# A change to a kernel

A Trainium2 kernel in Tile. Each change is traced through the code before it is run; then its result is given, and at the end why.

## The inputs

From the reference program:

~~~python
D_MODEL = 1024
BATCH = 1
SEQ = 1024
DEPTH = 1
CHUNK = 64
PLE_DIM = 256
HG_HEADS = 4
HG_DK = 128
HG_DV = (D_MODEL // 2) // HG_HEADS
HG_WIDTH = HG_HEADS * HG_DV
ML_HEADS = 4
ML_DV = (D_MODEL // 2) // ML_HEADS
ML_DQK = ML_DV // 2
ML_WIDTH = ML_HEADS * ML_DV
MIX_WIDTH = HG_WIDTH + ML_WIDTH
CONV_K = 4
D_FF = ((8 * D_MODEL + 3 * 256 - 1) // (3 * 256)) * 256
ALPHA = float((2 * DEPTH) ** 0.25)
BETA = float((8 * DEPTH) ** -0.25)
LN_EPS = 1e-5
RMS_EPS = 1e-6
ML_I_BIAS = -2.0
ML_F_BIAS_LO = 3.0
ML_F_BIAS_HI = 6.0
PROJ_SIZES = (
    HG_HEADS * HG_DK,
    HG_HEADS * HG_DK,
    HG_WIDTH,
    HG_WIDTH,
    ML_HEADS * ML_DQK,
    ML_HEADS * ML_DQK,
    ML_WIDTH,
    ML_WIDTH,
    ML_HEADS,
    ML_HEADS,
)
PROJ_WIDTH = sum(PROJ_SIZES)
kernel_name = "hymba_hgrn2_mlstm_deepnorm_block"
_first_inputs = setup_inputs
_narrow_inputs = setup_inputs
~~~

The reference program's inputs, by name, type and shape:

~~~text
x: float32 [1, 1024, 1024]
p: float32 [1, 1, 1024, 256]
w_in: float32 [1, 1024, 3592]
b_in: float32 [1, 3592]
hg_lb_logits: float32 [2, 512]
ml_conv_w: float32 [1, 4, 512]
ml_conv_b: float32 [1, 512]
hg_norm_g: float32 [1, 512]
ml_norm_g: float32 [1, 512]
w_out: float32 [1, 1024, 1024]
ln1_g: float32 [1, 1024]
ln1_b: float32 [1, 1024]
w_ffn_gate: float32 [1, 1024, 2816]
w_ffn_up: float32 [1, 1024, 2816]
w_ffn_down: float32 [1, 2816, 1024]
ln2_g: float32 [1, 1024]
ln2_b: float32 [1, 1024]
ple_w_proj: float32 [1, 256, 1024]
ple_w_gate: float32 [1, 1024, 1024]
ple_b_gate: float32 [1, 1024]
~~~

## The kernel

This version passes the check below.

~~~python
from contextlib import ExitStack
import numpy as np
import concourse.bass as bass
import concourse.tile as tile
from concourse import mybir
from concourse._compat import with_exitstack
F32 = mybir.dt.float32
F32R = mybir.dt.float32r
U8 = mybir.dt.uint8
AF = mybir.ActivationFunctionType
OP = mybir.AluOpType
AX = mybir.AxisListType
PSUM = bass.MemoryType.PSUM
DRAM = bass.MemoryType.DRAM
P = 128
S = 1024
D = 1024
NC = 8
KT = 8
DFF = 2816
NF = DFF // P
HB = 512
LEVELS = (1, 2, 4, 8, 16, 32, 64)
ALPHA = 2.0 ** 0.25
LN_EPS = 1e-5
RMS_EPS = 1e-6
NEG = -1e30
class Ctx:
    pass
@with_exitstack
def block_kernel(ctx, tc, a, out):
    g = Ctx()
    g.tc, g.nc, g.a, g.out = tc, tc.nc, a, out
    nc = tc.nc
    g.act, g.dve, g.pool, g.pe, g.sp = nc.scalar, nc.vector, nc.gpsimd, nc.tensor, nc.sync
    consts = ctx.enter_context(tc.tile_pool(name="consts", bufs=1))
    dram = ctx.enter_context(tc.tile_pool(name="dram", bufs=1, space=DRAM))
    xt = ctx.enter_context(tc.tile_pool(name="xt", bufs=4))
    mp = ctx.enter_context(tc.tile_pool(name="mp", bufs=16))
    g.hv_d = dram.tile([NC, P, 512], F32, name="hv_d")
    g.mv_d = dram.tile([NC, P, 512], F32, name="mv_d")
    g.mq_d = dram.tile([NC, P, 4, P], F32, name="mq_d")
    g.x1_d = dram.tile([NC, P, D], F32, name="x1_d")
    g.pp_d = dram.tile([NC, P, D], F32, name="pp_d")
    g.h_d = dram.tile([NF, P, S], F32, name="h_d")
    def const(name, p_=consts):
        t = p_.tile(list(a[name].shape), F32, name="c_" + name, bufs=1)
        g.sp.dma_start(t, a[name])
        return t
    def big(name):
        return xt.tile([P, KT, HB], F32R, tag="big", bufs=4, name=name)
    def mtile(name):
        return mp.tile([P, HB], F32, tag="m", bufs=16, name=name)
    def split(hi, lo, raw):
        g.act.copy(hi, raw)
        g.dve.tensor_sub(lo, raw, hi.bitcast(F32))
    def mm3(acc, lhs, rhs, first, last):
        (lh, ll), (rh, rl) = lhs, rhs
        g.pe.matmul(acc, lh, rh, start=first, stop=False)
        g.pe.matmul(acc, lh, rl, start=False, stop=False)
        g.pe.matmul(acc, ll, rh, start=False, stop=last)
    def weights(pool_, width, nraw, nhl):
        def wtile(src, n=1024):
            raw = pool_.tile([P, width], F32, name="wraw", bufs=nraw)
            g.sp.dma_start(raw[:, :n], src)
            hi = pool_.tile([P, width], F32R, name="whi", bufs=nhl)
            lo = pool_.tile([P, width], F32R, name="wlo", bufs=nhl)
            split(hi[:, :n], lo[:, :n], raw[:, :n])
            return hi, lo
        return wtile
    def bcast(nm, p_, n=D):
        t = p_.tile([P, n], F32, name="b_" + nm, bufs=1)
        g.sp.dma_start(t, bass.AP(tensor=a[nm].tensor, offset=a[nm].offset, ap=[[0, P], [1, n]]))
        return t
    g.const, g.big, g.mtile, g.split, g.mm3, g.weights, g.bcast = const, big, mtile, split, mm3, weights, bcast
    g.ident = const("ident")
    g.ln1c = const("ln1c")
    g.m8 = consts.tile([P, 8], F32)
    g.dve.memset(g.m8, -0.5)
    def ln_rows(y, p_):
        st = p_.tile([P, 2, 6], F32, name="st6")
        for s in range(2):
            g.dve.bn_stats(st[:, s], y[:, s * HB:(s + 1) * HB])
        mv = p_.tile([P, 2], F32, name="mvs")
        g.dve.bn_aggr(mv, st)
        ve = p_.tile([P, 1], F32, name="ve")
        g.dve.tensor_scalar(ve, mv[:, 1:2], LN_EPS, None, op0=OP.add)
        rs = p_.tile([P, 1], F32, name="rsd")
        g.pool.tensor_tensor(rs, ve, g.m8[:, :1], op=OP.pow)
        g.dve.tensor_scalar(y, y, mv[:, 0:1], rs, op0=OP.subtract, op1=OP.mult)
    g.ln_rows = ln_rows
    g.mix = {}
    with tc.tile_pool(name="wp", bufs=3) as wp:
        g.wp = wp
        g.wtile = weights(wp, 1056, 2, 3)
        with ExitStack() as es:
            mixers(g, es)
        with ExitStack() as es:
            out_proj(g, es)
    with ExitStack() as es:
        ffn_up(g, es)
    with ExitStack() as es:
        ffn_down(g, es)
def mixers(g, es):
    a, act, dve, pool, pe, sp = g.a, g.act, g.dve, g.pool, g.pe, g.sp
    wtile, mm3, split, mtile = g.wtile, g.mm3, g.split, g.mtile
    ident = g.ident
    kc = es.enter_context(g.tc.tile_pool(name="kc", bufs=1))
    mx = es.enter_context(g.tc.tile_pool(name="mx", bufs=2))
    ps = es.enter_context(g.tc.tile_pool(name="psA", bufs=1, space=PSUM))
    def bank(tag, shape, name):
        return ps.tile(shape, F32, tag=tag, bufs={"ft": 2, "hg": 3, "ml": 3}[tag], name=name)
    xh, xl = [], []
    for b in range(2):
        xh.append(g.big("xh"))
        xl.append(g.big("xl"))
    def load_x(k):
        for b in range(2):
            raw = mtile("xraw")
            act.dma_start(raw, a["xT"][:, k, b * HB:(b + 1) * HB])
            split(xh[b][:, k], xl[b][:, k], raw)
    mvg = [wtile(a["wt0"][:, kk], 1056) for kk in range(2)]
    gts = kc.tile([P, NC, 8], F32)
    accs = [bank(("ft", "ft", "hg", "hg", "hg", "ml", "ml", "ml")[t], [P, 512], f"tok{t}") for t in range(NC)]
    def xs(t, k):
        tt = slice((t % 4) * P, (t % 4 + 1) * P)
        return xh[t // 4][:, k, tt], xl[t // 4][:, k, tt]
    def ws(hl, k, n):
        return tuple(w[:, (k % 4) * n:(k % 4 + 1) * n] for w in hl[k // 4])
    for k in range(KT):
        load_x(k)
        for t in range(NC):
            mm3(accs[t][:, :264], xs(t, k), ws(mvg, k, 264), k == 0, k == KT - 1)
    btok = g.bcast("btok", kc, 1032)
    fbias = g.const("fbias", kc)
    lbl = g.const("lbl", kc)
    convw = g.const("convw", kc)
    convb = g.const("convb", kc)
    normg = g.const("normg", kc)
    causal = g.const("causal", kc)
    eye4 = g.const("eye4", kc)
    def stage(nm):
        return mx.tile([P, HB], F32, name="st", bufs=2)
    def put_tok(c, acc, off, n, dst):
        vs = stage("vs")
        dve.tensor_add(vs[:, :n], acc[:, :n], btok[:, off:off + n])
        if n == 264:
            dve.tensor_copy(gts[:, c], vs[:, 256:264])
        act.dma_start(dst, vs[:, 0:256])
    for t in range(NC):
        put_tok(t, accs[t], 0, 264, g.mv_d[t, :, 0:256])
    def tok_group(nm, off, dst, d0):
        hl = [wtile(a[nm][:, kk], 1024) for kk in range(2)]
        for t in range(NC):
            acc = bank("ft", [P, 512], "ft")
            for k in range(KT):
                mm3(acc[:, :256], xs(t, k), ws(hl, k, 256), k == 0, k == KT - 1)
            put_tok(t, acc, off, 256, dst[t, :, d0:d0 + 256])
    def f_tile(i, evac):
        hi, lo = (t[:, :1024].rearrange("p (k f) -> p k f", k=KT) for t in wtile(a["wf"][i]))
        for b in range(2):
            acc = bank("ft", [P, 512], "ft")
            for k in range(KT):
                mm3(acc, (hi[:, k], lo[:, k]), (xh[b][:, k], xl[b][:, k]), k == 0, k == KT - 1)
            evac(b, acc)
    tok_group("wt1", 264, g.mv_d, 256)
    sm = {}
    for nm in ("ab", "en", "u1", "cr", "lf", "ig"):
        sm[nm] = kc.tile([P, NC, 4], F32, name="gp_" + nm)
    z = gts[:, :, 4:8]
    ab, en, u1, cr = sm["ab"], sm["en"], sm["u1"], sm["cr"]
    dve.scalar_tensor_tensor(ab, z, -1.0, z, op0=OP.mult, op1=OP.max)
    act.activation(en, ab, AF.Exp, scale=-1.0)
    dve.tensor_scalar(u1, en, 1.0, None, op0=OP.add)
    act.activation(ab, u1, AF.Ln)
    dve.scalar_tensor_tensor(cr, u1, -1.0, en, op0=OP.add, op1=OP.subtract)
    dve.reciprocal(u1, u1)
    dve.tensor_mul(cr, cr, u1)
    dve.tensor_sub(ab, ab, cr)
    dve.scalar_tensor_tensor(sm["lf"], z, 0.0, ab, op0=OP.min, op1=OP.subtract)
    dve.tensor_copy(sm["ig"], gts[:, :, 0:4])
    nfb = kc.tile([P, 4], F32)
    dve.tensor_scalar(nfb, fbias[:, 0:4], -1.0, None, op0=OP.mult)
    lb = kc.tile([P, 4], F32)
    omlb = kc.tile([P, 4], F32)
    le = kc.tile([P, 4, 2], F32)
    lm = kc.tile([P, 4], F32)
    dve.tensor_max(lm, lbl[:, :, 0], lbl[:, :, 1])
    for r in range(2):
        dve.tensor_sub(le[:, :, r], lbl[:, :, r], lm)
    act.activation(le, le, AF.Exp)
    dve.tensor_add(lm, le[:, :, 0], le[:, :, 1])
    dve.reciprocal(lm, lm)
    dve.tensor_mul(lb, le[:, :, 0], lm)
    dve.tensor_mul(omlb, le[:, :, 1], lm)
    for j in range(4):
        up = mx.tile([P, 3 + S], F32, name="upad", bufs=1)
        dve.memset(up[:, 0:3], 0.0)
        def conv_evac(b, acc):
            act.activation(up[:, 3 + b * HB:3 + (b + 1) * HB], acc, AF.Identity,
                           bias=fbias[:, 8 + j:9 + j], scale=1.0)
            r = stage("st")
            s0 = b * HB
            dve.tensor_scalar(r, up[:, s0:s0 + HB], convw[:, j, 0:1], convb[:, j:j + 1], op0=OP.mult, op1=OP.add)
            for k in range(1, 4):
                dve.scalar_tensor_tensor(r, up[:, s0 + k:s0 + k + HB], convw[:, j, k:k + 1], r,
                                         op0=OP.mult, op1=OP.add)
            act.activation(r, r, AF.Silu)
            act.dma_start(g.mq_d[4 * b:4 * b + 4, :, j].rearrange("c p t -> p c t"),
                          r.rearrange("p (c t) -> p c t", c=4))
        f_tile(8 + j, conv_evac)
    def staged(nm, n=512):
        t = g.wp.tile([P, 1056], F32, name="wraw", bufs=2)
        sp.dma_start(t[:, :n], a[nm].rearrange("p h t -> p (h t)"))
        return t[:, :n].rearrange("p (h t) -> p h t", t=P)
    sel = kc.tile([P, 2, P], F32R)
    selr = staged("sel")
    dve.tensor_copy(sel, selr[:, 0:2])
    lhsD = [kc.tile([P, P], F32R, name=f"lhsD{i}") for i in range(2)]
    wrow = [kc.tile([P, P], F32R, name=f"wrow{i}") for i in range(2)]
    for i in range(2):
        dve.tensor_copy(lhsD[i], selr[:, 2])
        dve.tensor_copy(wrow[i], selr[:, 3])
    ind = staged("ind")
    rhsD = [kc.tile([P, 4, P], F32R, name="rhsD0")] * 2
    dve.tensor_copy(rhsD[0], ind)
    rcol = [kc.tile([64, P], F32, name=f"rcol{i}") for i in range(2)]
    for i in range(2):
        dve.memset(rcol[i], 0.0)
    lvl = kc.tile([P, 7, 256], U8)
    for l0, l1 in ((0, 4), (4, 7)):
        n = (l1 - l0) * 256
        raw = g.wp.tile([P, 1056], F32, name="wraw", bufs=2)
        rv = raw[:, :n].rearrange("p (l t) -> p l t", t=256)
        sp.dma_start(rv, a["lvl"][:, l0:l1])
        dve.tensor_copy(lvl[:, l0:l1], rv)
    ones_row = kc.tile([4, P], F32)
    dve.memset(ones_row, 1.0)
    Cst = kc.tile([P, 2, 129], F32)
    dve.memset(Cst, 0.0)
    mst = [kc.tile([4, 1], F32, name=f"mst{i}") for i in range(2)]
    dve.memset(mst[0], 0.0)
    mixT = g.mix
    for k in (4, 5, 6, 7, 0, 1, 2, 3):
        for b in range(2):
            mixT[k, b] = mtile(f"mix{k}")
    def rms(tag, views, scale_r):
        sq = mx.tile([P, 4, P], F32, name="sq", bufs=1)
        for sl, v in views:
            act.activation(sq[:, sl], v, AF.Square)
        ss = mx.tile([P, 4], F32, name="ss" + tag)
        dve.tensor_reduce(ss, sq, axis=AX.X, op=OP.add)
        if scale_r is not None:
            dve.tensor_mul(ss, ss, scale_r)
            dve.tensor_mul(ss, ss, scale_r)
        dve.tensor_scalar(ss, ss, 1.0 / P, RMS_EPS, op0=OP.mult, op1=OP.add)
        rs = mx.tile([P, 4], F32, name="rs" + tag)
        pool.tensor_tensor(rs, ss, g.m8[:, :4], op=OP.pow)
        if scale_r is not None:
            dve.tensor_mul(rs, rs, scale_r)
        on = mx.tile([P, 4, P], F32, name="on" + tag, bufs=1)
        for sl, v in views:
            n = len(range(4)[sl])
            dve.tensor_mul(on[:, sl], v, rs[:, sl][:, :, None].to_broadcast([P, n, P]))
        return on
    def mlstm(c):
        i = c % 2
        qk = mx.tile([P, 4, P], F32, name="mqk")
        sp.dma_start(qk, g.mq_d[c])
        v = mx.tile([P, 4, 129], F32, name="mv")
        sp.dma_start(v[:, :, 0:P], g.mv_d[c].rearrange("p (h d) -> p h d", h=4))
        dve.memset(v[:, :, P:P + 1], 1.0)
        pg = bank("ml", [P, 2, P], "pg")
        pe.transpose(pg[0:4, 0], sm["ig"][:, c], ident)
        pe.transpose(pg[0:4, 1], sm["lf"][:, c], ident)
        mprev, mnew = mst[i], mst[1 - i]
        def row(nm, dt=F32, bufs=1):
            return mx.tile([4, P], dt, name=nm, bufs=bufs)
        gg = row("g")
        dve.tensor_tensor_scan(gg, ones_row, pg[0:4, 1], 0.0, op0=OP.mult, op1=OP.add)
        ar = row("ar")
        dve.tensor_sub(ar, pg[0:4, 0], gg)
        M = row("M")
        dve.tensor_tensor_scan(M, ar, ar, mprev, op0=OP.max, op1=OP.max)
        dve.tensor_add(mnew, gg[:, P - 1:P], M[:, P - 1:P])
        nme = mx.tile([4, 1], F32, name="nme")
        dve.tensor_scalar(nme, M[:, P - 1:P], -1.0, None, op0=OP.mult)
        mt = row("mt")
        dve.tensor_add(mt, gg, M)
        act.activation(rcol[i][32:36], mt, AF.Exp, scale=-1.0)
        act.activation(rcol[i][0:4], ar, AF.Exp, bias=nme, scale=1.0)
        wi = row("wi")
        act.activation(wi, M, AF.Exp, bias=mprev, scale=-1.0)
        mh = row("mh", F32R)
        dve.tensor_scalar(mh, M, -1.0, None, op0=OP.mult)
        ml = row("ml")
        dve.scalar_tensor_tensor(ml, M, -1.0, mh.bitcast(F32), op0=OP.mult, op1=OP.subtract)
        eb = eye4[0:4, :, None].to_broadcast([4, 4, P])
        dve.tensor_mul(rhsD[i][0:4], mh.bitcast(F32)[:, None, :].to_broadcast([4, 4, P]), eb)
        dve.tensor_mul(rhsD[i][32:36], ml[:, None, :].to_broadcast([4, 4, P]), eb)
        ah = row("ah", F32R)
        dve.tensor_copy(ah, ar)
        dve.tensor_copy(lhsD[i][64:68], ah.bitcast(F32))
        dve.tensor_sub(lhsD[i][96:100], ar, ah.bitcast(F32))
        wh = row("wh", F32R)
        dve.tensor_copy(wh, wi)
        dve.tensor_copy(wrow[i][0:4], wh.bitcast(F32))
        dve.tensor_sub(wrow[i][32:36], wi, wh.bitcast(F32))
        pc = bank("ml", [P, 64], "pc")
        pe.transpose(pc, rcol[i], ident[0:64, 0:64])
        cols = mx.tile([P, 64], F32, name="cols")
        act.copy(cols, pc)
        pw = bank("ml", [P, 2, P], "pw")
        for p in range(2):
            pe.matmul(pw[:, p], sel[:, p], wrow[i], start=True, stop=True)
        qw = mx.tile([P, 2, P], F32, name="qw", bufs=1)
        dve.scalar_tensor_tensor(qw, qk[:, 0:2], 0.125, pw, op0=OP.mult, op1=OP.mult)
        wold = mx.tile([P, 2], F32, name="wold")
        dve.tensor_copy(wold, pw[:, :, P - 1])
        pd = bank("ml", [P, 4, P], "pd")
        pe.matmul(pd, lhsD[i], rhsD[i], start=True, stop=True)
        E = mx.tile([P, 4, P], F32, name="E")
        dve.tensor_tensor(E, pd, causal[:, None, :].to_broadcast([P, 4, P]), op=OP.min)
        act.activation(E, E, AF.Exp)
        for q in range(2):
            pr = slice(64 * q, 64 * q + 64)
            pq = bank("ml", [P, 2, P], "pq")
            for p in range(2):
                pe.matmul(pq[:, p], qk[pr, 2 + p], qk[pr, p], start=True, stop=True)
            Eq = E[:, q::2]
            dve.scalar_tensor_tensor(Eq, pq, 0.125, Eq, op0=OP.mult, op1=OP.mult)
        pk = bank("ml", [P, 2, P], "pk")
        for p in range(2):
            pe.transpose(pk[:, p], qk[:, 2 + p], ident)
        kws = mx.tile([P, 4, 64], F32, name="kws", bufs=1)
        dve.tensor_mul(kws, pk.rearrange("p a (b d) -> p (a b) d", b=2),
                       cols[:, 0:4, None].to_broadcast([P, 4, 64]))
        views = []
        den = mx.tile([P, 4], F32, name="den")
        for q in range(2):
            pr = slice(64 * q, 64 * q + 64)
            pn = bank("ml", [P, 2, 129], "pn")
            for p in range(2):
                pe.matmul(pn[:, p], E[:, 2 * p + q], v[:, 2 * p + q], start=True, stop=c == 0)
                if c:
                    pe.matmul(pn[:, p], qw[pr, p], Cst[pr, p], start=False, stop=True)
            dn = den[:, q::2]
            dve.tensor_max(dn, pn[:, :, P], cols[:, 32 + q:36:2])
            dve.scalar_tensor_tensor(dn, pn[:, :, P], -1.0, dn, op0=OP.mult, op1=OP.max)
            views.append((slice(q, 4, 2), pn[:, :, 0:P]))
        dve.reciprocal(den, den)
        if c < NC - 1:
            pst = bank("ml", [P, 2, 129], "pst")
            for h in range(4):
                pe.matmul(pst[64 * (h % 2):64 * (h % 2) + 64, h // 2], kws[:, h], v[:, h], start=True, stop=True)
            for p in range(2):
                dve.scalar_tensor_tensor(Cst[:, p], Cst[:, p], wold[:, p:p + 1], pst[:, p], op0=OP.mult, op1=OP.add)
        on = rms("m", views, den)
        pt = bank("ml", [P, 4, P], "pt")
        for h in range(4):
            pe.transpose(pt[:, h], on[:, h], ident)
        tt = slice((c % 4) * P, (c % 4 + 1) * P)
        for h in range(4):
            act.copy(mixT[4 + h, c // 4][:, tt], pt[:, h])
    for c in range(NC):
        mlstm(c)
    def hf_tile(h):
        r = []
        def evac(b, acc):
            f = mx.tile([P, HB], F32, name="f")
            k = mx.tile([P, HB], F32, name="k")
            act.activation(f, acc, AF.Sigmoid, bias=fbias[:, h:h + 1], scale=1.0)
            act.activation(k, acc, AF.Sigmoid, bias=nfb[:, h:h + 1], scale=-1.0)
            dve.tensor_scalar(f, f, omlb[:, h:h + 1], lb[:, h:h + 1], op0=OP.mult, op1=OP.add)
            dve.tensor_scalar(k, k, omlb[:, h:h + 1], None, op0=OP.mult)
            r.append((f, k))
        f_tile(h, evac)
        return r
    def hq_tile(h):
        r = []
        def evac(b, acc):
            q = mx.tile([P, HB], F32, name="q")
            act.activation(q, acc, AF.Silu, bias=fbias[:, 4 + h:5 + h], scale=1.0)
            r.append(q)
        f_tile(4 + h, evac)
        return r
    state = {}
    def hgrn(h, b, q, k, f):
        v = mx.tile([P, 4, P], F32, name="hv")
        sp.dma_start(v, g.hv_d[4 * b:4 * b + 4, :, h * P:(h + 1) * P].rearrange("c p d -> p c d"))
        q, k, f = (t.rearrange("p (c t) -> p c t", c=4) for t in (q, k, f))
        A = mx.tile([P, 4, P], F32, name="A")
        pd = bank("hg", [P, 4, P], "sc")
        for c in range(4):
            pe.matmul(pd[:, c], k[:, c], q[:, c], start=True, stop=True)
        dve.tensor_mul(A, pd, ident[:, None, :].to_broadcast([P, 4, P]))
        dve.tensor_mul(q, q, f)
        tot = f.rearrange("p c t -> p (c t)")
        for li, L in enumerate(LEVELS):
            pd = bank("hg", [P, 4, P], "sc")
            n = 2 * L
            if L == 64:
                for c in range(4):
                    pe.matmul(pd[0:64, c, 0:64], k[:, c, 0:64], q[:, c, 64:128], start=True, stop=True)
                act.copy(A[0:64, :, 64:128], pd[0:64, :, 0:64])
            else:
                for c in range(4):
                    pe.matmul(pd[:, c], k[:, c], q[:, c], start=True, stop=True)
                vw = lambda t: t.rearrange("p h (b n) -> p (h b) n", n=n)[:, :, L:n]
                dve.copy_predicated(vw(A), lvl[:, li].rearrange("p (b l) -> p b l", l=L), vw(pd))
            nb = 256 // L
            tv = tot.rearrange("p (b two) -> p b two", two=2)
            qv = q.rearrange("p h (b n) -> p (h b) n", n=n)[:, :, L:n]
            kv = k.rearrange("p h (b n) -> p (h b) n", n=n)[:, :, 0:L]
            dve.tensor_mul(qv, qv, tv[:, :, 0:1].to_broadcast([P, nb, L]))
            dve.tensor_mul(kv, kv, tv[:, :, 1:2].to_broadcast([P, nb, L]))
            nt = mx.tile([P, nb], F32, name=f"tot{L}", bufs=1 if L < 64 else 2)
            dve.tensor_mul(nt, tv[:, :, 0], tv[:, :, 1])
            tot = nt
        pk = bank("hg", [P, 4, P], "pkt")
        for c in range(4):
            pe.transpose(pk[:, c], k[:, c], ident)
        kt = mx.tile([P, 4, P], F32, name="kt", bufs=1)
        act.copy(kt, pk)
        pst = bank("hg", [P, 4, P], "hst")
        for c in range(4):
            pe.matmul(pst[:, c], kt[:, c], v[:, c], start=True, stop=True)
        Sn = mx.tile([P, 4, P], F32, name="Sn", bufs=2)
        for c in range(4):
            prev = Sn[:, c - 1] if c else state.get(h)
            if prev is None:
                dve.tensor_copy(Sn[:, c], pst[:, c])
            else:
                dve.scalar_tensor_tensor(Sn[:, c], prev, tot[:, c:c + 1], pst[:, c], op0=OP.mult, op1=OP.add)
        po = bank("hg", [P, 4, P], "po")
        for c in range(4):
            prev = Sn[:, c - 1] if c else state.get(h)
            pe.matmul(po[:, c], A[:, c], v[:, c], start=True, stop=prev is None)
            if prev is not None:
                pe.matmul(po[:, c], q[:, c], prev, start=False, stop=True)
        state[h] = Sn[:, 3]
        on = rms("h", [(slice(0, 4), po)], None)
        pt = bank("hg", [P, 4, P], "pt")
        for c in range(4):
            pe.transpose(pt[:, c], on[:, c], ident)
        act.copy(mixT[h, b], pt.rearrange("p c t -> p (c t)"))
    def head(h):
        fk = hf_tile(h)
        qs = hq_tile(h)
        for b in range(2):
            hgrn(h, b, qs[b], fk[b][1], fk[b][0])
    for hp in range(2):
        tok_group(f"wt{2 + hp}", 520 + 256 * hp, g.hv_d, 256 * hp)
        head(2 * hp)
        head(2 * hp + 1)
    for j in (4, 5, 6, 7, 0, 1, 2, 3):
        def gate_evac(b, acc):
            r = stage("st")
            act.activation(r, acc, AF.Silu if j < 4 else AF.Sigmoid, bias=fbias[:, 12 + j:13 + j], scale=1.0)
            m = mixT[j, b]
            dve.scalar_tensor_tensor(m, m, normg[:, j:j + 1], r, op0=OP.mult, op1=OP.mult)
        f_tile(12 + j, gate_evac)
KORD = (4, 5, 6, 7, 0, 1, 2, 3)
def out_proj(g, es):
    a, act, dve, pool, pe, sp = g.a, g.act, g.dve, g.pool, g.pe, g.sp
    wtile, mm3, split = g.wtile, g.mm3, g.split
    lnp = es.enter_context(g.tc.tile_pool(name="lnp", bufs=2))
    ps = es.enter_context(g.tc.tile_pool(name="psB", bufs=1, space=PSUM))
    ln1g, ln1b = g.bcast("ln1g", lnp), g.bcast("ln1b", lnp)
    g.x1T = {}
    def acc_bank(name):
        return ps.tile([P, 512], F32, tag="wo", bufs=6, name=name)
    def w_out(b):
        mh, ml = g.big("mixh"), g.big("mixl")
        for k in KORD:
            split(mh[:, k], ml[:, k], g.mix[k, b])
        ys = [lnp.tile([P, D], F32, name="y", bufs=5) for _ in range(4)]
        for t in range(4):
            act.dma_start(ys[t], a["x"][(4 * b + t) * P:(4 * b + t + 1) * P])
        for s in range(2):
            accs = [acc_bank(f"wo{t}") for t in range(4)]
            for i, k in enumerate(KORD):
                if i % 2 == 0:
                    hi, lo = wtile(a["wo"][s, k // 2])
                ks = slice((k % 2) * HB, (k % 2 + 1) * HB)
                for t in range(4):
                    tt = slice(t * P, (t + 1) * P)
                    mm3(accs[t], (mh[:, k, tt], ml[:, k, tt]), (hi[:, ks], lo[:, ks]), i == 0, i == KT - 1)
            for t in range(4):
                hs = slice(s * HB, (s + 1) * HB)
                dve.scalar_tensor_tensor(ys[t][:, hs], ys[t][:, hs], ALPHA, accs[t], op0=OP.mult, op1=OP.add)
        for t in range(4):
            g.ln_rows(ys[t], lnp)
        for k in range(KT):
            pt = ps.tile([P, 4, P], F32, tag="pt", bufs=2, name="pt")
            for t in range(4):
                pe.transpose(pt[:, t], ys[t][:, k * P:(k + 1) * P], g.ident)
            g.x1T[k, b] = g.mtile(f"x1T{k}")
            act.activation(g.x1T[k, b], pt.rearrange("p c t -> p (c t)"), AF.Identity,
                           bias=g.ln1c[:, 1, k:k + 1], scale=g.ln1c[:, 0, k:k + 1])
        for t in range(4):
            dve.tensor_mul(ys[t], ys[t], ln1g)
            dve.tensor_add(ys[t], ys[t], ln1b)
            act.dma_start(g.x1_d[4 * b + t], ys[t])
    for b in range(2):
        w_out(b)
    wpp = [wtile(a["wpp"][s]) for s in range(2)]
    for b in range(2):
        ph, pl = (t[:, :1024].rearrange("p (k t) -> p k t", k=2) for t in wtile(a["pT"][b]))
        for t in range(4):
            tt = slice(t * P, (t + 1) * P)
            for s in range(2):
                pp = acc_bank("pp")
                for k in range(2):
                    ks = slice(k * HB, (k + 1) * HB)
                    mm3(pp, (ph[:, k, tt], pl[:, k, tt]), tuple(w[:, ks] for w in wpp[s]), k == 0, k == 1)
                r = lnp.tile([P, HB], F32, name="ppo")
                act.copy(r, pp)
                act.dma_start(g.pp_d[4 * b + t, :, s * HB:(s + 1) * HB], r)
def ffn_up(g, es):
    a, act, dve, pool, pe, sp = g.a, g.act, g.dve, g.pool, g.pe, g.sp
    cb = es.enter_context(g.tc.tile_pool(name="cb", bufs=3))
    fw = es.enter_context(g.tc.tile_pool(name="fw", bufs=4))
    ps = es.enter_context(g.tc.tile_pool(name="psC", bufs=2, space=PSUM))
    x = g.x1T
    def summed(name):
        return fw.tile([P, HB], F32, tag="ws", bufs=3, name=name)
    def combo(t, terms):
        for k in range(4):
            (k0, b0), op = terms[0], None
            raw = x[k0 + k, b0]
            if len(terms) > 1:
                (k1, b1), op = terms[1]
                raw = summed("xs")
                dve.tensor_tensor(raw, x[k0 + k, b0], x[k1 + k, b1], op=op)
            g.split(t[:, k], t[:, 4 + k], raw)
        return t
    def cbt(name):
        return cb.tile([P, KT, HB], F32R, tag="cb", bufs=3, name=name)
    ADD, SUB = OP.add, OP.subtract
    XA = combo(g.big("XA"), [(0, 0)])
    XB = combo(g.big("XB"), [(0, 0), ((4, 0), ADD)])
    XC = combo(g.big("XC"), [(4, 1)])
    XD = combo(g.big("XD"), [(0, 1), ((4, 1), ADD)])
    XE = combo(cbt("XE"), [(0, 0), ((4, 1), ADD)])
    XF = combo(cbt("XF"), [(0, 1), ((0, 0), SUB)])
    XG = combo(cbt("XG"), [(4, 0), ((4, 1), SUB)])
    def product(name, wa, wb, op, xc):
        raw = wa
        if wb is not None:
            raw = summed("wsum")
            dve.tensor_tensor(raw, wa, wb, op=op)
        hi = fw.tile([P, 4, P], F32R, name="fhi", bufs=8)
        lo = fw.tile([P, 4, P], F32R, name="flo", bufs=8)
        g.split(hi.rearrange("p k f -> p (k f)"), lo.rearrange("p k f -> p (k f)"), raw)
        acc = ps.tile([P, HB], F32, tag="q", bufs=8, name=name)
        for k in range(4):
            g.mm3(acc, (hi[:, k], lo[:, k]), (xc[:, k], xc[:, 4 + k]), k == 0, k == 3)
        return acc
    def keep(acc, name):
        t = fw.tile([P, HB], F32, tag="S", bufs=3, name=name)
        act.copy(t, acc)
        return t
    for f in range(NF):
        G = fw.tile([P, 1024], F32, name="wG", bufs=2)
        sp.dma_start(G, a["wg"][f])
        U = fw.tile([P, 1024], F32, name="wU", bufs=2)
        sp.dma_start(U, a["wu"][f])
        g0, g1, u0, u1 = G[:, 0:HB], G[:, HB:], U[:, 0:HB], U[:, HB:]
        s3 = keep(product("m3", u0, u1, SUB, XA), "s3")
        m5 = product("m5", u1, None, None, XB)
        c12 = g.mtile("c12")
        dve.tensor_add(c12, m5, s3)
        s2 = keep(product("m2", g0, None, None, XD), "s2")
        d = g.mtile("d")
        pool.tensor_sub(d, s3, s2)
        m4 = product("m4", g1, g0, SUB, XC)
        c21 = g.mtile("c21")
        dve.tensor_add(c21, m4, s2)
        sil1 = g.mtile("sil1")
        act.activation(sil1, c21, AF.Silu)
        s1 = keep(product("m1", g0, u1, ADD, XE), "s1")
        pool.tensor_add(d, d, s1)
        w = g.mtile("w")
        pool.tensor_sub(w, c21, c12)
        dve.tensor_add(w, w, d)
        m6 = product("m6", g0, u0, ADD, XF)
        h1 = g.mtile("h1")
        dve.tensor_add(h1, m6, d)
        dve.tensor_mul(h1, h1, sil1)
        act.dma_start(g.h_d[f, :, HB:], h1)
        m7 = product("m7", g1, u1, ADD, XG)
        sil0 = g.mtile("sil0")
        dve.tensor_add(sil0, m7, w)
        act.activation(sil0, sil0, AF.Silu)
        dve.tensor_mul(sil0, sil0, c12)
        act.dma_start(g.h_d[f, :, 0:HB], sil0)
def ffn_down(g, es):
    a, act, dve, pool, pe, sp = g.a, g.act, g.dve, g.pool, g.pe, g.sp
    mm3, split = g.mm3, g.split
    wd = es.enter_context(g.tc.tile_pool(name="wd", bufs=3))
    fp = es.enter_context(g.tc.tile_pool(name="fp", bufs=2))
    ps = es.enter_context(g.tc.tile_pool(name="psD", bufs=1, space=PSUM))
    wtile = g.weights(wd, 1024, 3, 3)
    ln2g, ln2b, pleb = (g.bcast(n, fp) for n in ("ln2g", "ln2b", "pleb"))
    def acc_bank(name):
        return ps.tile([P, 512], F32, tag="dn", bufs=6, name=name)
    def down(b):
        ys = [fp.tile([P, D], F32, name="y", bufs=8) for _ in range(4)]
        for t in range(4):
            act.dma_start(ys[t], g.x1_d[4 * b + t])
        for s in range(2):
            accs = [acc_bank(f"dn{t}") for t in range(4)]
            for f in range(NF):
                if f % 2 == 0:
                    hi, lo = wtile(a["wd"][s, f // 2])
                ks = slice((f % 2) * HB, (f % 2 + 1) * HB)
                hr = g.mtile("hr")
                sp.dma_start(hr, g.h_d[f, :, b * HB:(b + 1) * HB])
                hh = fp.tile([P, HB], F32R, name="hh", bufs=3)
                hl = fp.tile([P, HB], F32R, name="hl", bufs=3)
                split(hh, hl, hr)
                for t in range(4):
                    tt = slice(t * P, (t + 1) * P)
                    mm3(accs[t], (hh[:, tt], hl[:, tt]), (hi[:, ks], lo[:, ks]), f == 0, f == NF - 1)
            for t in range(4):
                ss = slice(s * HB, (s + 1) * HB)
                dve.scalar_tensor_tensor(ys[t][:, ss], ys[t][:, ss], ALPHA, accs[t], op0=OP.mult, op1=OP.add)
        x2h, x2l = g.big("x2h"), g.big("x2l")
        for t in range(4):
            tt = slice(t * P, (t + 1) * P)
            g.ln_rows(ys[t], fp)
            dve.tensor_mul(ys[t], ys[t], ln2g)
            dve.tensor_add(ys[t], ys[t], ln2b)
            for j in range(2):
                pt = ps.tile([P, 4, P], F32, tag="pt", bufs=2, name="pt")
                for q in range(4):
                    pe.transpose(pt[:, q], ys[t][:, (4 * j + q) * P:(4 * j + q + 1) * P], g.ident)
                js = slice(4 * j, 4 * j + 4)
                split(x2h[:, js, tt], x2l[:, js, tt], pt)
        return ys, x2h, x2l
    def ple(b, ys, x2h, x2l):
        for s in range(2):
            ss = slice(s * HB, (s + 1) * HB)
            w4 = None
            accs = [acc_bank(f"pg{t}") for t in range(4)]
            for k in range(KT):
                if k % 2 == 0:
                    hi, lo = wtile(a["wpg"][s, k // 2])
                ks = slice((k % 2) * HB, (k % 2 + 1) * HB)
                for t in range(4):
                    tt = slice(t * P, (t + 1) * P)
                    mm3(accs[t], (x2h[:, k, tt], x2l[:, k, tt]), (hi[:, ks], lo[:, ks]), k == 0, k == KT - 1)
            for t in range(4):
                pp = g.mtile("pp")
                sp.dma_start(pp, g.pp_d[4 * b + t, :, ss])
                zg = fp.tile([P, HB], F32, name="zg")
                dve.tensor_add(zg, accs[t], pleb[:, ss])
                act.activation(zg, zg, AF.Sigmoid)
                dve.tensor_mul(zg, zg, pp)
                o = fp.tile([P, HB], F32, name="o")
                dve.tensor_add(o, zg, ys[t][:, ss])
                act.dma_start(g.out[(4 * b + t) * P:(4 * b + t + 1) * P, ss], o)
    parts = [down(b) for b in range(2)]
    for b in range(2):
        ple(b, *parts[b])
def _layout(inputs):
    i = {k: np.asarray(v) for k, v in inputs.items()}
    c = np.ascontiguousarray
    w = i["w_in"][0]
    bi = i["b_in"][0]
    HQ, HF, HV, HG, MQ, MK, MV, MO, GT = 0, 512, 1024, 1536, 2048, 2304, 2560, 3072, 3584
    cols = [HF + 128 * h for h in range(4)] + [HQ + 128 * h for h in range(4)]
    cols += [MQ, MQ + 128, MK, MK + 128]
    cols += [HG + 128 * h for h in range(4)] + [MO + 128 * h for h in range(4)]
    def ftile(m, c0):
        return m[:, c0:c0 + P].reshape(-1, P, P).transpose(1, 0, 2).reshape(P, -1)
    def tokw(m):
        n = m.shape[1]
        return c(m.reshape(2, 4, P, n).transpose(2, 0, 1, 3).reshape(P, 2, 4 * n))
    def halves(m):
        kk = m.shape[0] // 256
        return c(m.reshape(kk, 2, P, 2, HB).transpose(3, 0, 2, 1, 4).reshape(2, kk, P, 2 * HB))
    toks = [np.concatenate([w[:, MV:MV + 256], w[:, GT:GT + 8]], 1)]
    toks += [w[:, o:o + 256] for o in (MV + 256, HV, HV + 256)]
    r = {}
    r["x"] = i["x"][0]
    r["xT"] = c(i["x"][0].T.reshape(KT, P, S).transpose(1, 0, 2))
    r["pT"] = c(i["p"][0, 0].T.reshape(2, P, 2, HB).transpose(2, 1, 0, 3).reshape(2, P, 2 * HB))
    r["wf"] = c(np.stack([ftile(w, k) for k in cols]))
    for n, t in enumerate(toks):
        r[f"wt{n}"] = tokw(t)
    r["btok"] = c(np.concatenate([bi[MV:MV + 256], bi[GT:GT + 8], bi[MV + 256:MV + 512], bi[HV:HV + 512]]))
    r["fbias"] = c(np.stack([bi[k:k + P] for k in cols], 1))
    r["lbl"] = c(i["hg_lb_logits"].reshape(2, 4, P).transpose(2, 1, 0))
    r["convw"] = c(i["ml_conv_w"][0].reshape(4, 4, P).transpose(2, 1, 0))
    r["convb"] = c(i["ml_conv_b"][0].reshape(4, P).T)
    r["normg"] = c(np.concatenate([i["hg_norm_g"][0].reshape(4, P), i["ml_norm_g"][0].reshape(4, P)]).T)
    r["ln1c"] = c(np.stack([i["ln1_g"][0].reshape(KT, P).T, i["ln1_b"][0].reshape(KT, P).T], 1))
    r["wo"] = halves(i["w_out"][0])
    r["wg"] = c(np.stack([ftile(i["w_ffn_gate"][0], f * P) for f in range(NF)]))
    r["wu"] = c(np.stack([ftile(i["w_ffn_up"][0], f * P) for f in range(NF)]))
    r["wd"] = halves(i["w_ffn_down"][0])
    r["wpp"] = halves(i["ple_w_proj"][0])[:, 0]
    r["wpg"] = halves(i["ple_w_gate"][0])
    for nm, k in (("ln1g", "ln1_g"), ("ln1b", "ln1_b"), ("ln2g", "ln2_g"), ("ln2b", "ln2_b"), ("pleb", "ple_b_gate")):
        r[nm] = c(i[k][0])
    return r
def _shape_constants():
    r = {}
    r["ident"] = np.eye(P, dtype=np.float32)
    s = np.arange(P)
    lvl = np.zeros((P, 7, 4, 64), np.float32)
    for li, L in enumerate(LEVELS):
        tsec = s[(s // L) % 2 == 1]
        m = (s[:, None] // (2 * L) == tsec[None] // (2 * L)) & ((s[:, None] // L) % 2 == 0)
        lvl[:, li] = m[:, None, :]
    r["lvl"] = lvl.reshape(P, 7, 256)
    r["causal"] = np.where(s[:, None] <= s[None], 0.0, NEG).astype(np.float32)
    eye4 = np.zeros((P, 4), np.float32)
    eye4[:4] = np.eye(4)
    r["eye4"] = eye4
    sel = np.zeros((P, 4, P), np.float32)
    for p in range(2):
        for q in range(2):
            for base in (0, 32):
                sel[base + 2 * p + q, p, 64 * q:64 * q + 64] = 1.0
    sel[0:4, 2] = 1.0
    sel[32:36, 2] = 1.0
    r["sel"] = sel
    ind = np.zeros((P, 4, P), np.float32)
    for h in range(4):
        ind[64 + h, h] = 1.0
        ind[96 + h, h] = 1.0
    r["ind"] = ind
    return r
def kernel(**inputs):
    import concourse.bacc as bacc
    from concourse.bass_utils import run_bass_kernel_spmd as run
    nc = bacc.Bacc("TRN2", target_bir_lowering=False, num_devices=1)
    arrays = {**_layout(inputs), **_shape_constants()}
    args = {}
    feed = {}
    for name, v in arrays.items():
        v = np.ascontiguousarray(v)
        feed["in_" + name] = v
        args[name] = nc.dram_tensor("in_" + name, v.shape, mybir.dt.from_np(v.dtype), kind="ExternalInput").ap()
    out = nc.dram_tensor("out_0", (S, D), F32, kind="ExternalOutput").ap()
    with tile.TileContext(nc) as tc:
        block_kernel(tc, args, out)
    r = run(nc, [feed], core_ids=[0])
    return r.results[0]["out_0"].reshape(1, S, D)
~~~

## The check

Each version is built for the chip and then run in the instruction-level simulator with its race detector on. The run must end, and the outputs must be finite and agree with the reference within bounds. A version can fail by a data race, a semaphore race, a deadlock, NaN or inf, wrong values, a read of memory that it has not written, or a refusal by the build. The simulator fills memory that was never written with NaN and refuses most reads of bytes that still belong to an earlier tile. Tile gives a tile its slot at its first write; tiles of one tag take their slots in the order in which the code first writes them, while other ready work may be reordered; a deadlock over slots is found when the kernel is built.

## Change 1, to the kernel above

~~~diff
--- before.py
+++ after.py
@@ -63,8 +63,8 @@
         def wtile(src, n=1024):
             raw = pool_.tile([P, width], F32, name="wraw", bufs=nraw)
             g.sp.dma_start(raw[:, :n], src)
-            hi = pool_.tile([P, width], F32R, name="whi", bufs=nhl)
-            lo = pool_.tile([P, width], F32R, name="wlo", bufs=nhl)
+            hl = pool_.tile([P, 2, width], F32R, name="whl", bufs=nhl)
+            hi, lo = hl[:, 0], hl[:, 1]
             split(hi[:, :n], lo[:, :n], raw[:, :n])
             return hi, lo
         return wtile
@@ -90,7 +90,7 @@
         g.dve.tensor_scalar(y, y, mv[:, 0:1], rs, op0=OP.subtract, op1=OP.mult)
     g.ln_rows = ln_rows
     g.mix = {}
-    with tc.tile_pool(name="wp", bufs=3) as wp:
+    with tc.tile_pool(reuse_waits="tile", name="wp", bufs=3) as wp:
         g.wp = wp
         g.wtile = weights(wp, 1056, 2, 3)
         with ExitStack() as es:
@@ -105,11 +105,11 @@
     a, act, dve, pool, pe, sp = g.a, g.act, g.dve, g.pool, g.pe, g.sp
     wtile, mm3, split, mtile = g.wtile, g.mm3, g.split, g.mtile
     ident = g.ident
-    kc = es.enter_context(g.tc.tile_pool(name="kc", bufs=1))
-    mx = es.enter_context(g.tc.tile_pool(name="mx", bufs=2))
-    ps = es.enter_context(g.tc.tile_pool(name="psA", bufs=1, space=PSUM))
+    kc = es.enter_context(g.tc.tile_pool(reuse_waits="tile", name="kc", bufs=1))
+    mx = es.enter_context(g.tc.tile_pool(reuse_waits="tile", name="mx", bufs=2))
+    ps = es.enter_context(g.tc.tile_pool(reuse_waits="tile", name="psA", bufs=1, space=PSUM))
     def bank(tag, shape, name):
-        return ps.tile(shape, F32, tag=tag, bufs={"ft": 2, "hg": 3, "ml": 3}[tag], name=name)
+        return ps.tile(shape, F32, tag=tag, bufs={"ft": 2, "gt": 1, "hg": 3, "ml": 2}[tag], name=name)
     xh, xl = [], []
     for b in range(2):
         xh.append(g.big("xh"))
@@ -121,7 +121,7 @@
             split(xh[b][:, k], xl[b][:, k], raw)
     mvg = [wtile(a["wt0"][:, kk], 1056) for kk in range(2)]
     gts = kc.tile([P, NC, 8], F32)
-    accs = [bank(("ft", "ft", "hg", "hg", "hg", "ml", "ml", "ml")[t], [P, 512], f"tok{t}") for t in range(NC)]
+    accs = [bank(("ft", "ft", "gt", "hg", "hg", "hg", "ml", "ml")[t], [P, 512], f"tok{t}") for t in range(NC)]
     def xs(t, k):
         tt = slice((t % 4) * P, (t % 4 + 1) * P)
         return xh[t // 4][:, k, tt], xl[t // 4][:, k, tt]
@@ -131,7 +131,11 @@
         load_x(k)
         for t in range(NC):
             mm3(accs[t][:, :264], xs(t, k), ws(mvg, k, 264), k == 0, k == KT - 1)
-    btok = g.bcast("btok", kc, 1032)
+    btok = kc.tile([P, 520], F32)
+    def load_btok(off, n):
+        src = a["btok"]
+        sp.dma_start(btok[:, :n], bass.AP(tensor=src.tensor, offset=src.offset + off, ap=[[0, P], [1, n]]))
+    load_btok(0, 520)
     fbias = g.const("fbias", kc)
     lbl = g.const("lbl", kc)
     convw = g.const("convw", kc)
@@ -156,10 +160,10 @@
             for k in range(KT):
                 mm3(acc[:, :256], xs(t, k), ws(hl, k, 256), k == 0, k == KT - 1)
             put_tok(t, acc, off, 256, dst[t, :, d0:d0 + 256])
-    def f_tile(i, evac):
+    def f_tile(i, evac, tag="ft"):
         hi, lo = (t[:, :1024].rearrange("p (k f) -> p k f", k=KT) for t in wtile(a["wf"][i]))
         for b in range(2):
-            acc = bank("ft", [P, 512], "ft")
+            acc = bank(tag, [P, 512], tag)
             for k in range(KT):
                 mm3(acc, (hi[:, k], lo[:, k]), (xh[b][:, k], xl[b][:, k]), k == 0, k == KT - 1)
             evac(b, acc)
@@ -193,17 +197,18 @@
     dve.reciprocal(lm, lm)
     dve.tensor_mul(lb, le[:, :, 0], lm)
     dve.tensor_mul(omlb, le[:, :, 1], lm)
+    up = kc.tile([P, 3 + HB], F32, name="upad")
     for j in range(4):
-        up = mx.tile([P, 3 + S], F32, name="upad", bufs=1)
-        dve.memset(up[:, 0:3], 0.0)
         def conv_evac(b, acc):
-            act.activation(up[:, 3 + b * HB:3 + (b + 1) * HB], acc, AF.Identity,
-                           bias=fbias[:, 8 + j:9 + j], scale=1.0)
+            if b == 0:
+                dve.memset(up[:, 0:3], 0.0)
+            else:
+                dve.tensor_copy(up[:, 0:3], up[:, HB:HB + 3])
+            act.activation(up[:, 3:3 + HB], acc, AF.Identity, bias=fbias[:, 8 + j:9 + j], scale=1.0)
             r = stage("st")
-            s0 = b * HB
-            dve.tensor_scalar(r, up[:, s0:s0 + HB], convw[:, j, 0:1], convb[:, j:j + 1], op0=OP.mult, op1=OP.add)
+            dve.tensor_scalar(r, up[:, 0:HB], convw[:, j, 0:1], convb[:, j:j + 1], op0=OP.mult, op1=OP.add)
             for k in range(1, 4):
-                dve.scalar_tensor_tensor(r, up[:, s0 + k:s0 + k + HB], convw[:, j, k:k + 1], r,
+                dve.scalar_tensor_tensor(r, up[:, k:k + HB], convw[:, j, k:k + 1], r,
                                          op0=OP.mult, op1=OP.add)
             act.activation(r, r, AF.Silu)
             act.dma_start(g.mq_d[4 * b:4 * b + 4, :, j].rearrange("c p t -> p c t"),
@@ -368,7 +373,7 @@
         r = []
         def evac(b, acc):
             f = mx.tile([P, HB], F32, name="f")
-            k = mx.tile([P, HB], F32, name="k")
+            k = mx.tile([P, HB], F32, name="k", bufs=3)
             act.activation(f, acc, AF.Sigmoid, bias=fbias[:, h:h + 1], scale=1.0)
             act.activation(k, acc, AF.Sigmoid, bias=nfb[:, h:h + 1], scale=-1.0)
             dve.tensor_scalar(f, f, omlb[:, h:h + 1], lb[:, h:h + 1], op0=OP.mult, op1=OP.add)
@@ -379,7 +384,7 @@
     def hq_tile(h):
         r = []
         def evac(b, acc):
-            q = mx.tile([P, HB], F32, name="q")
+            q = mx.tile([P, HB], F32, name="q", bufs=3)
             act.activation(q, acc, AF.Silu, bias=fbias[:, 4 + h:5 + h], scale=1.0)
             r.append(q)
         f_tile(4 + h, evac)
@@ -449,32 +454,48 @@
         qs = hq_tile(h)
         for b in range(2):
             hgrn(h, b, qs[b], fk[b][1], fk[b][0])
+    load_btok(520, 512)
     for hp in range(2):
-        tok_group(f"wt{2 + hp}", 520 + 256 * hp, g.hv_d, 256 * hp)
+        tok_group(f"wt{2 + hp}", 256 * hp, g.hv_d, 256 * hp)
         head(2 * hp)
         head(2 * hp + 1)
+    for s in range(2):
+        pw = wtile(a["wpp"][s])
+        for b in range(2):
+            ph, pl = (t[:, :1024].rearrange("p (k t) -> p k t", k=2) for t in wtile(a["pT"][b]))
+            for t in range(4):
+                tt = slice(t * P, (t + 1) * P)
+                pp = bank("gt", [P, 512], "pp")
+                for k in range(2):
+                    ks = slice(k * HB, (k + 1) * HB)
+                    mm3(pp, (ph[:, k, tt], pl[:, k, tt]), tuple(w[:, ks] for w in pw), k == 0, k == 1)
+                r = stage("ppo")
+                act.copy(r, pp)
+                act.dma_start(g.pp_d[4 * b + t, :, s * HB:(s + 1) * HB], r)
     for j in (4, 5, 6, 7, 0, 1, 2, 3):
         def gate_evac(b, acc):
             r = stage("st")
             act.activation(r, acc, AF.Silu if j < 4 else AF.Sigmoid, bias=fbias[:, 12 + j:13 + j], scale=1.0)
             m = mixT[j, b]
             dve.scalar_tensor_tensor(m, m, normg[:, j:j + 1], r, op0=OP.mult, op1=OP.mult)
-        f_tile(12 + j, gate_evac)
+        f_tile(12 + j, gate_evac, "gt")
 KORD = (4, 5, 6, 7, 0, 1, 2, 3)
 def out_proj(g, es):
     a, act, dve, pool, pe, sp = g.a, g.act, g.dve, g.pool, g.pe, g.sp
     wtile, mm3, split = g.wtile, g.mm3, g.split
-    lnp = es.enter_context(g.tc.tile_pool(name="lnp", bufs=2))
-    ps = es.enter_context(g.tc.tile_pool(name="psB", bufs=1, space=PSUM))
-    ln1g, ln1b = g.bcast("ln1g", lnp), g.bcast("ln1b", lnp)
+    lnp = es.enter_context(g.tc.tile_pool(reuse_waits="tile", name="lnp", bufs=2))
+    ps = es.enter_context(g.tc.tile_pool(reuse_waits="tile", name="psB", bufs=1, space=PSUM))
     g.x1T = {}
     def acc_bank(name):
         return ps.tile([P, 512], F32, tag="wo", bufs=6, name=name)
+    mixhl = []
+    for b in range(2):
+        mixhl.append((g.big("mixh"), g.big("mixl")))
+        for k in KORD:
+            split(mixhl[b][0][:, k], mixhl[b][1][:, k], g.mix[k, b])
     def w_out(b):
-        mh, ml = g.big("mixh"), g.big("mixl")
-        for k in KORD:
-            split(mh[:, k], ml[:, k], g.mix[k, b])
-        ys = [lnp.tile([P, D], F32, name="y", bufs=5) for _ in range(4)]
+        mh, ml = mixhl[b]
+        ys = [lnp.tile([P, D], F32, name="y", bufs=4) for _ in range(4)]
         for t in range(4):
             act.dma_start(ys[t], a["x"][(4 * b + t) * P:(4 * b + t + 1) * P])
         for s in range(2):
@@ -499,52 +520,39 @@
             act.activation(g.x1T[k, b], pt.rearrange("p c t -> p (c t)"), AF.Identity,
                            bias=g.ln1c[:, 1, k:k + 1], scale=g.ln1c[:, 0, k:k + 1])
         for t in range(4):
-            dve.tensor_mul(ys[t], ys[t], ln1g)
-            dve.tensor_add(ys[t], ys[t], ln1b)
             act.dma_start(g.x1_d[4 * b + t], ys[t])
-    for b in range(2):
-        w_out(b)
-    wpp = [wtile(a["wpp"][s]) for s in range(2)]
-    for b in range(2):
-        ph, pl = (t[:, :1024].rearrange("p (k t) -> p k t", k=2) for t in wtile(a["pT"][b]))
-        for t in range(4):
-            tt = slice(t * P, (t + 1) * P)
-            for s in range(2):
-                pp = acc_bank("pp")
-                for k in range(2):
-                    ks = slice(k * HB, (k + 1) * HB)
-                    mm3(pp, (ph[:, k, tt], pl[:, k, tt]), tuple(w[:, ks] for w in wpp[s]), k == 0, k == 1)
-                r = lnp.tile([P, HB], F32, name="ppo")
-                act.copy(r, pp)
-                act.dma_start(g.pp_d[4 * b + t, :, s * HB:(s + 1) * HB], r)
+    w_out(0)
+    g.XA = x_combo(g, g.big("XA"), [(0, 0)], dve, g.mtile)
+    g.XB = x_combo(g, g.big("XB"), [(0, 0), ((4, 0), OP.add)], dve, g.mtile)
+    w_out(1)
+def x_combo(g, t, terms, eng, tmp):
+    for k in range(4):
+        k0, b0 = terms[0]
+        raw = g.x1T[k0 + k, b0]
+        if len(terms) > 1:
+            (k1, b1), op = terms[1]
+            raw = tmp("xs")
+            eng.tensor_tensor(raw, g.x1T[k0 + k, b0], g.x1T[k1 + k, b1], op=op)
+        g.split(t[:, k], t[:, 4 + k], raw)
+    return t
 def ffn_up(g, es):
     a, act, dve, pool, pe, sp = g.a, g.act, g.dve, g.pool, g.pe, g.sp
-    cb = es.enter_context(g.tc.tile_pool(name="cb", bufs=3))
-    fw = es.enter_context(g.tc.tile_pool(name="fw", bufs=4))
-    ps = es.enter_context(g.tc.tile_pool(name="psC", bufs=2, space=PSUM))
-    x = g.x1T
+    cb = es.enter_context(g.tc.tile_pool(reuse_waits="tile", name="cb", bufs=3))
+    fs = es.enter_context(g.tc.tile_pool(reuse_waits="tile", name="fs", bufs=3))
+    fw = es.enter_context(g.tc.tile_pool(reuse_waits="tile", name="fw", bufs=4))
+    ps = es.enter_context(g.tc.tile_pool(reuse_waits="tile", name="psC", bufs=2, space=PSUM))
     def summed(name):
         return fw.tile([P, HB], F32, tag="ws", bufs=3, name=name)
-    def combo(t, terms):
-        for k in range(4):
-            (k0, b0), op = terms[0], None
-            raw = x[k0 + k, b0]
-            if len(terms) > 1:
-                (k1, b1), op = terms[1]
-                raw = summed("xs")
-                dve.tensor_tensor(raw, x[k0 + k, b0], x[k1 + k, b1], op=op)
-            g.split(t[:, k], t[:, 4 + k], raw)
-        return t
+    combo = lambda t, terms, eng: x_combo(g, t, terms, eng, summed)
     def cbt(name):
         return cb.tile([P, KT, HB], F32R, tag="cb", bufs=3, name=name)
     ADD, SUB = OP.add, OP.subtract
-    XA = combo(g.big("XA"), [(0, 0)])
-    XB = combo(g.big("XB"), [(0, 0), ((4, 0), ADD)])
-    XC = combo(g.big("XC"), [(4, 1)])
-    XD = combo(g.big("XD"), [(0, 1), ((4, 1), ADD)])
-    XE = combo(cbt("XE"), [(0, 0), ((4, 1), ADD)])
-    XF = combo(cbt("XF"), [(0, 1), ((0, 0), SUB)])
-    XG = combo(cbt("XG"), [(4, 0), ((4, 1), SUB)])
+    XA, XB = g.XA, g.XB
+    XD = combo(g.big("XD"), [(0, 1), ((4, 1), ADD)], dve)
+    XC = combo(g.big("XC"), [(4, 1)], dve)
+    XE = combo(cbt("XE"), [(0, 0), ((4, 1), ADD)], pool)
+    XF = combo(cbt("XF"), [(0, 1), ((0, 0), SUB)], dve)
+    XG = combo(cbt("XG"), [(4, 0), ((4, 1), SUB)], pool)
     def product(name, wa, wb, op, xc):
         raw = wa
         if wb is not None:
@@ -558,7 +566,7 @@
             g.mm3(acc, (hi[:, k], lo[:, k]), (xc[:, k], xc[:, 4 + k]), k == 0, k == 3)
         return acc
     def keep(acc, name):
-        t = fw.tile([P, HB], F32, tag="S", bufs=3, name=name)
+        t = fs.tile([P, HB], F32, tag="S", bufs=3, name=name)
         act.copy(t, acc)
         return t
     for f in range(NF):
@@ -598,17 +606,22 @@
 def ffn_down(g, es):
     a, act, dve, pool, pe, sp = g.a, g.act, g.dve, g.pool, g.pe, g.sp
     mm3, split = g.mm3, g.split
-    wd = es.enter_context(g.tc.tile_pool(name="wd", bufs=3))
-    fp = es.enter_context(g.tc.tile_pool(name="fp", bufs=2))
-    ps = es.enter_context(g.tc.tile_pool(name="psD", bufs=1, space=PSUM))
+    wd = es.enter_context(g.tc.tile_pool(reuse_waits="tile", name="wd", bufs=3))
+    fp = es.enter_context(g.tc.tile_pool(reuse_waits="tile", name="fp", bufs=2))
+    ps = es.enter_context(g.tc.tile_pool(reuse_waits="tile", name="psD", bufs=1, space=PSUM))
     wtile = g.weights(wd, 1024, 3, 3)
     ln2g, ln2b, pleb = (g.bcast(n, fp) for n in ("ln2g", "ln2b", "pleb"))
+    ln1g, ln1b = (g.bcast(n, fp) for n in ("ln1g", "ln1b"))
+    for r in (ln1g, ln1b):
+        dve.tensor_scalar(r, r, ALPHA, None, op0=OP.mult)
     def acc_bank(name):
         return ps.tile([P, 512], F32, tag="dn", bufs=6, name=name)
     def down(b):
         ys = [fp.tile([P, D], F32, name="y", bufs=8) for _ in range(4)]
         for t in range(4):
             act.dma_start(ys[t], g.x1_d[4 * b + t])
+            dve.tensor_mul(ys[t], ys[t], ln1g)
+            dve.tensor_add(ys[t], ys[t], ln1b)
         for s in range(2):
             accs = [acc_bank(f"dn{t}") for t in range(4)]
             for f in range(NF):
@@ -625,7 +638,7 @@
                     mm3(accs[t], (hh[:, tt], hl[:, tt]), (hi[:, ks], lo[:, ks]), f == 0, f == NF - 1)
             for t in range(4):
                 ss = slice(s * HB, (s + 1) * HB)
-                dve.scalar_tensor_tensor(ys[t][:, ss], ys[t][:, ss], ALPHA, accs[t], op0=OP.mult, op1=OP.add)
+                dve.tensor_add(ys[t][:, ss], ys[t][:, ss], accs[t])
         x2h, x2l = g.big("x2h"), g.big("x2l")
         for t in range(4):
             tt = slice(t * P, (t + 1) * P)
~~~

### Trace

1. Hunks in order.
 - `weights`: `whi`/`wlo` become one `whl` tile `[P, 2, width]`, 3 bufs.
 - Most pools gain `reuse_waits="tile"`.
 - `psA` banks: ft 2, new gt 1, hg 3, ml 3→2; the `accs` tags are reassigned.
 - `btok`: 1032→520 columns, loaded twice.
 - `f_tile` gains `tag`.
 - `upad`: one 515-column tile in `kc` with a carried halo.
 - `k` and `q`: 3 bufs.
 - The `pp_d` projection moves into `mixers`, on gt; the gate tiles also use gt.
 - `out_proj`: both mix splits come first, `y` 5→4, the ln1 affine goes, XA and XB are made between the halves.
 - `ffn_up`: the `fs` pool, `x_combo`, pool-engine adds.
 - `ffn_down`: ln1 affine times ALPHA, then a plain add.

2. `whl`: `hi, lo = hl[:, 0], hl[:, 1]` are each `[P, width]`, so `[:, :n]` and the later rearranges keep their shapes. ACT writes the first half; DVE reads it and writes the second half. Per slot, 2·1056·4 = 8448 bytes, equal to the two former 4224-byte tiles. The halves are disjoint and the write/read pair is tracked in the tile.

3. PSUM total: 2+1+3+2 = 8 banks. The token accumulators take ft, ft, gt, hg×3, ml×2, exactly those counts, so all eight are live together and `put_tok` frees them.

4. ml at two banks: is there a cycle in `mlstm`? The order is pg, pc, pw, pd, pq0, pq1, pk, pn0, pn1, pst, pt. pg is done after `gg` and `ar`. pc ends with `act.copy(cols, pc)`, pw with `qw` and `wold`, pd with the `min`, each pq with its multiply into `Eq`, pk with `kws`. Each of these needs at most its own bank and a predecessor's.

5. The tight place is pn0 and pn1: both stay live until `rms`, through `views`. pst is written before `rms` in the code and needs a third bank, so its first matmul waits for pn0's release. That release needs `act.activation(sq...)`, the reduce, the `pow` and `dve.tensor_mul(on[:, sl], v, ...)`. Does any of these need pst? They read pn, `den` and `sq`; only `Cst` reads pst. The `Cst` update stands earlier in DVE code order, but it is not ready until pst exists, and other ready work may be placed ahead of it. So `rms` goes first, frees pn0 and pn1, then pst takes a bank and pt the other. On PE, `rms` needs nothing behind pst. Chunk 7 has no pst at all. Chunk 0: pn0 has no Cst matmul, same banks. There is a stall here but no cycle.

6. `Cst` order: chunk c's pn matmuls read Cst before the update that reads pst; delaying the update keeps that order, and chunk c+1 reads it afterwards as a tracked dependence.

7. `btok`: the array has 264+256+512 = 1032 entries. The first load covers 0..519: offset 0 with n 264, and 264 with n 256, end at 520. The second covers 520..1031; offsets are then 0 and 256, n 256. The overwrite of columns 0..511 is ordered behind the earlier `put_tok` reads of the same tile.

8. Halo: at b=0 columns 0..2 are zero and columns 3..514 hold tokens 0..511. At b=1 `up[:, HB:HB + 3]` is columns 512..514, tokens 509..511, copied to 0..2 before the activation overwrites 3..514. Tap k at output t reads column t+k, token 512+t+k−3, as before. For j=1 the memset follows the previous taps' reads. The source and destination of the copy do not overlap.

9. SBUF in `mixers`: btok 4128→2080, upad 4128→2080 (padded), `k` and `q` +2048 each. Net zero, so the earlier fit carries over.

10. Moved projection: `pw` holds one whl slot and pT[0], pT[1] the other two; s=1's `pw` waits for the release of s=0's. One gt bank cycles matmul, copy, release. The local `pw` does not touch `mlstm`'s own `pw`. For s=0,1 and b=0,1 all of `pp_d` is written before `ple` reads it. The gate evacuation on a single gt bank similarly serializes b=0 and b=1.

11. big slots: four hold xh and xl until the last gate matmul. mixh and mixl for both b then take all four, each needing only `mixers` results. XA and XB wait for w_out(0)'s reads of the first pair; XD and XC wait for w_out(1). No producer waits on a later one.

12. m slots: the 16 mix tiles are all split up front, so all become free. x1T[·,0] takes 8, the four `xs` take 4, and x1T[·,1] needs 8. Four are unused, so the last four need the xs slots. Does the rotation point at x1T[·,0], still needed by XE, XF and XG? Slots come from a free pool, so the tiles that are done, xs, supply them. xs ends with its split into XB, which needs only big slots freed by w_out(0). The total live is exactly 16 and it closes.

13. `x_combo`: XA reads x1T[0..3, 0], XB adds x1T[4..7, 0]; both were written in w_out(0). `g.XA` and `g.XB` are read in `ffn_up` under those names. The pool-engine adds are SBUF to SBUF fp32, legal there; no PSUM operand reaches GpSimd. XE, XF and XG keep their operands and signs.

14. ln1: `x1_d` now stores normalized rows. `down` computes y·(ALPHA·g) + ALPHA·b, then adds `accs[t]`; this equals ALPHA·(y·g+b)+acc. The x1T path keeps its own `ln1c`. `ln1g` and `ln1b` are loaded and scaled before use.

15. `ffn_down` bytes: consts 608, xt 65536, mp 32768, wd 12288+24576, fp 5·4096+8·4096+6·2048+8192+320 = 74048. Sum 209824 against about 212,800 (about 208 KiB): about 3,000 bytes are left. `ffn_up` only moves S between pools, and `out_proj` shrinks.

16. `reuse_waits="tile"`: its implementation is not among the printed lines; nothing printed shows it dropping an order.

17. Weighed: no address, sign or lifetime fault was found. The riskiest new access is pst's first write with two ml banks while pn0 and pn1 are live; it closes with `on = rms("m", views, den)`, which needs no pst. Next is the exact 16-tile fit of m. The forecast is a pass, with a slot deadlock as the main remaining risk.

Verdict before the run: it passes the check (chance of passing: 86 in 100).

### Result

The version passed the check.

## Why change 1 passed

A near version deadlocked:

~~~text
DeadlockException: Deadlock detected!
Tile wG_5879 (needed by I-5880, InstDMACopy from kernel.py::574) is waiting for a slot of tag 'wG' (without tag= or offset=, a tile's tag is its name) of pool 'fw' (bufs=2); all of that tag's slots are held by wG_5559, wG_5719.
Tile wU_5881 (needed by I-5882, InstDMACopy from kernel.py::576) is waiting for a slot of tag 'wU' (without tag= or offset=, a tile's tag is its name) of pool 'fw' (bufs=2); all of that tag's slots are held by wU_5561, wU_5721.
Tile wsum_5695 (needed by I-5696, InstTensorTensor from kernel.py::560) is waiting for a slot of tag 'ws' of pool 'fw' (bufs=3); all of that tag's slots are held by wsum_5624, wsum_5647, wsum_5672.
[cut]
~~~

From that version to this one:

~~~diff
--- before.py
+++ after.py
@@ -523,8 +523,8 @@
             act.dma_start(g.x1_d[4 * b + t], ys[t])
     w_out(0)
-    g.XA = x_combo(g, g.big("XA"), [(0, 0)], dve)
-    g.XB = x_combo(g, g.big("XB"), [(0, 0), ((4, 0), OP.add)], dve)
+    g.XA = x_combo(g, g.big("XA"), [(0, 0)], dve, g.mtile)
+    g.XB = x_combo(g, g.big("XB"), [(0, 0), ((4, 0), OP.add)], dve, g.mtile)
     w_out(1)
-def x_combo(g, t, terms, eng):
+def x_combo(g, t, terms, eng, tmp):
     for k in range(4):
         k0, b0 = terms[0]
@@ -532,5 +532,5 @@
         if len(terms) > 1:
             (k1, b1), op = terms[1]
-            raw = g.mtile("xs")
+            raw = tmp("xs")
             eng.tensor_tensor(raw, g.x1T[k0 + k, b0], g.x1T[k1 + k, b1], op=op)
         g.split(t[:, k], t[:, 4 + k], raw)
@@ -544,5 +544,5 @@
     def summed(name):
         return fw.tile([P, HB], F32, tag="ws", bufs=3, name=name)
-    combo = lambda t, terms, eng: x_combo(g, t, terms, eng)
+    combo = lambda t, terms, eng: x_combo(g, t, terms, eng, summed)
     def cbt(name):
         return cb.tile([P, KT, HB], F32R, tag="cb", bufs=3, name=name)
~~~

The easiest place to break is tag `m`: 16 slots, and `ffn_up` starts with all 16 held by the `x1T` tiles. Their last readers are the combinations: XF for `x1T[0..3]` of both halves, XG for `x1T[4..7]` of both halves. XD, XE, XF and XG each need an `xs` temporary for every k.

The line that keeps it right is `combo = lambda t, terms, eng: x_combo(g, t, terms, eng, summed)`: `xs` comes from tag `ws` of `fw` (3 slots), whose temporaries are released by their own splits.

In the near version `raw = g.mtile("xs")` served every call. XD's first `xs` then waits for one of 16 slots, none released before XF or XG, which need `xs` themselves: a cycle. XB's use of `m` before `w_out(1)` is harmless, as only 8 + 4 slots are then taken.

The message shows `wG`, `wU` and `wsum` waiting in `fw`, likely the pile-up behind the stalled combinations; the printed part names no `xs`. The rule, first writes of one tag in code order, comes from the stated Tile behaviour; the `x1T` slots here are held until the last reader, and the cycle follows from the code.

On a chip. No chip run of this version is shown, and a pass in the simulator leaves that open.

The trace in hindsight. The pass was forecast, but the deciding place was only half traced. Step 12 counts `m` correctly through `w_out(1)` (8 + 4 + 8 against 16). It stops before `ffn_up`, where the 16 `x1T` tiles leave no `m` slot; step 13 checks operands and signs without naming `summed`.

Step 10 is false: "s=1's `pw` waits for the release of s=0's". `pT[0]` of s=0 is used up before `pT[1]`, while `pw` is needed through both, so a `whl` slot frees earlier.

Step 15's 209824 bytes recount correctly. Step 16 rested on an unprinted implementation. The pass settles for the checker the doubts about `pst` with two ml banks, the 16-slot fit and `reuse_waits`.

To carry over. When a helper with a temporary is shared between two phases, count the live tiles of the temporary's tag at each call site. If every slot holds an input whose last reader needs that temporary, the build deadlocks.
